# A change to a kernel

A Trainium2 kernel in Tile. Each change is traced through the code before it is run; then its result is given, and at the end why.

## The inputs

From the reference program:

~~~python
D_MODEL = 1024
BATCH = 1
SEQ = 1024
DEPTH = 2
DEC_BATCH = 1
DEC_SEQ = 32
PAST_LEN = 1024
CHUNK = 64
N_EVEN = (DEPTH + 1) // 2
N_ODD = DEPTH // 2
POOL_GROUPS = 4
POOL_WINDOWS = (2, 4, 8, 16)
POOL_WIDTH = D_MODEL // 2
POOL_GROUP_DIM = POOL_WIDTH // POOL_GROUPS
POOL_HIST = max(POOL_WINDOWS) - 1
ATT_WIDTH = D_MODEL // 2
ATT_HEADS = 8
ATT_HEAD_DIM = ATT_WIDTH // ATT_HEADS
LEFT_CHUNKS = 8
BAND = LEFT_CHUNKS * CHUNK
REL_CLIP = 128
ML_WIDTH = D_MODEL
ML_HEADS = 4
ML_HEAD_DIM = ML_WIDTH // ML_HEADS
EVEN_IN = 2 * POOL_WIDTH + 4 * ATT_WIDTH
ODD_IN = 5 * ML_WIDTH + 2 * ML_HEADS
RMS_EPS = 1e-6
LN_EPS = 1e-6
kernel_name = "chunk_pool_band_mlstm_stream"
_drawn_inputs = setup_inputs
def setup_inputs(seed: int = 0) -> dict:
    key = jax.random.key(seed)
    ks = jax.random.split(key, 20)
    nrm = jax.random.normal
    f32 = jnp.float32
    cache_rows = min(BAND, PAST_LEN)
    b_i = 0.1 * nrm(ks[16], (N_ODD, ML_HEADS), f32)
    b_f = jnp.linspace(3.0, 6.0, ML_HEADS, dtype=f32)[None, :] + 0.1 * nrm(ks[17], (N_ODD, ML_HEADS), f32)
    return {
        "x_prompt": nrm(ks[0], (BATCH, SEQ, D_MODEL), f32),
        "x_sample": nrm(ks[1], (DEC_BATCH, DEC_SEQ, D_MODEL), f32),
        "cache_pool": nrm(ks[2], (N_EVEN, DEC_BATCH, POOL_HIST, POOL_WIDTH), f32),
        "cache_k": nrm(ks[3], (N_EVEN, DEC_BATCH, cache_rows, ATT_HEADS, ATT_HEAD_DIM), f32),
        "cache_v": nrm(ks[4], (N_EVEN, DEC_BATCH, cache_rows, ATT_HEADS, ATT_HEAD_DIM), f32),
        "state_C": 0.05 * nrm(ks[5], (N_ODD, DEC_BATCH, ML_HEADS, ML_HEAD_DIM, ML_HEAD_DIM), f32),
        "state_n": 0.5 * jnp.abs(nrm(ks[6], (N_ODD, DEC_BATCH, ML_HEADS, ML_HEAD_DIM), f32)),
        "state_m": nrm(ks[7], (N_ODD, DEC_BATCH, ML_HEADS), f32),
        "norm_pre": 1.0 + 0.05 * nrm(ks[8], (DEPTH, D_MODEL), f32),
        "norm_post": 1.0 + 0.05 * nrm(ks[9], (DEPTH, D_MODEL), f32),
        "w_in_even": nrm(ks[10], (N_EVEN, D_MODEL, EVEN_IN), f32) * D_MODEL ** -0.5,
        "w_pool_mix": nrm(ks[11], (N_EVEN, POOL_GROUPS, POOL_GROUP_DIM, POOL_GROUP_DIM), f32) * POOL_GROUP_DIM ** -0.5,
        "pool_scale": 1.0 + 0.1 * nrm(ks[12], (N_EVEN, POOL_WIDTH), f32),
        "rel_bias": 0.5 * nrm(ks[13], (N_EVEN, ATT_HEADS, 2 * REL_CLIP + 1), f32),
        "w_out_even": nrm(ks[14], (N_EVEN, POOL_WIDTH + ATT_WIDTH, D_MODEL), f32) * (POOL_WIDTH + ATT_WIDTH) ** -0.5,
        "w_in_odd": nrm(ks[15], (N_ODD, D_MODEL, ODD_IN), f32) * D_MODEL ** -0.5,
        "b_gate_odd": jnp.concatenate([b_i, b_f], axis=-1),
        "mlstm_norm": 1.0 + 0.05 * nrm(ks[18], (N_ODD, ML_WIDTH), f32),
        "w_out_odd": nrm(ks[19], (N_ODD, ML_WIDTH, D_MODEL), f32) * ML_WIDTH ** -0.5,
    }
def setup_inputs(seed=0):
    import zlib
    import numpy as np
    out = dict(_drawn_inputs(seed))
    spreads = {}
    factors = {}
    for name, (base, spread) in spreads.items():
        noise = np.random.default_rng([zlib.crc32(name.encode()), seed]).standard_normal(out[name].shape)
        drawn = base * np.exp(spread * noise) if base else spread * noise
        out[name] = __import__('jax').numpy.asarray(drawn.astype(out[name].dtype))
    for name, factor in factors.items():
        out[name] = (out[name] * factor).astype(out[name].dtype)
    return out
~~~

## The kernel

This version passes the check below. Parts that the changes do not touch are left out, as marked.

~~~python
from contextlib import nullcontext
import concourse.bass as bass
import concourse.tile as tile
from concourse import bass_isa, mybir
from concourse.masks import make_identity
F32 = mybir.dt.float32
F32R = mybir.dt.float32r
AF = mybir.ActivationFunctionType
ALU = mybir.AluOpType
PSUM = bass.MemoryType.PSUM
DRAM = bass.MemoryType.DRAM
SEQ = 1024
DEC = 32
T = SEQ + DEC
GR = [(0, 384), (384, 384), (768, 288)]
NEG = -3.0e38
NPAIR = 4
NH1 = 4
NCH = 9
VW = 258
PLAN = ((("v", 1), ("q", 1), ("u", 3), ("gp", 3)), (("v", 2), ("q", 2), ("u", 2)), (("v", 3), ("q", 3), ("gp", 2)),
        (("u", 1), ("gp", 1), ("u", 0), ("gp", 0)))
def clen(c):
    return 128 if c < 8 else DEC
class Net:
# ... lines 26 to 59 left out
    def load_w(self, src, keep=None, eng=None, parts=False):
# ... lines 61 to 64 left out
        elif keep is None:
            wh = self.wp.tile([128, 8, 128], F32R, name="wh")
# ... lines 67 to 72 left out
            wr = self.wp.tile([128, 4, 128], F32, name="wr", bufs=2)
            self.wdma = nc.sync.dma_start(out=wr, in_=src[:, k]).ins
            nc.scalar.copy(out=wh[:, k], in_=wr)
            eng.tensor_tensor(out=wl[:, k], in0=wr, in1=wh[:, k].bitcast(F32), op=ALU.subtract)
        if parts:
            return (wh, wl), [lambda: part(0), lambda: part(1)]
        part(0)
        part(1)
        return wh, wl
    def mm3(self, p, w, x, ks, first, last):
        nc = self.nc
        wh, wl = w
        xh, xl = x
        for i, k in enumerate(ks):
            nc.tensor.matmul(out=p, lhsT=wh[:, k], rhs=xh[:, k], start=first and i == 0, stop=False)
            nc.tensor.matmul(out=p, lhsT=wh[:, k], rhs=xl[:, k], start=False, stop=False)
            nc.tensor.matmul(out=p, lhsT=wl[:, k], rhs=xh[:, k], start=False, stop=last and i == len(ks) - 1)
    def dense(self, w, xs, evac, groups=(0, 1, 2), pool=None):
        for gi in groups:
            s, n = GR[gi]
# ... lines 93 to 108 stand in the diff
                self.fills.pop(0)()
    def fill_all(self):
        self.fill(len(self.fills))
    def new_x(self, gi):
        n = GR[gi][1]
        xh = self.xp.tile([128, 8, n], F32R, name=f"xh{gi}")
        xl = self.xp.tile([128, 8, n], F32R, name=f"xl{gi}")
        return xh, xl
    def rnorm(self, acc, n, out, col=None, pool=None):
        self.nc.scalar.copy(out=out, in_=self.rnorm_p([acc], n, col, pool))
    def rnorm_p(self, accs, n, col=None, pool=None):
        nc = self.nc
        p = self.pn.tile([128, 512], F32, name="pm") if pool is None else pool.tile([128, 512], F32, name="pv")
        nf, rem = n // 128, n % 128
        nq = nf + (rem > 0)
        for c in range(nq):
            L = min(128, n - 128 * c)
            for i, acc in enumerate(accs):
# ... lines 127 to 129 left out
        y = self.tp.tile([128, 4], F32, name="rn_b", bufs=2) if col is None else col
# ... lines 131 to 148 left out
    def sumsq(self, acc, src, n, first, eng=None, nm="sqt"):
        nc = self.nc
        if first:
# ... lines 152 to 156 left out
    def split_x(self, x, k, src, g, eng=None, heng=None):
# ... lines 158 to 160 left out
        if g is None:
            nc.scalar.copy(out=xh[:, k], in_=src)
            eng.tensor_tensor(out=xl[:, k], in0=src, in1=xh[:, k].bitcast(F32), op=ALU.subtract)
        else:
            if heng is None:
# ... lines 166 to 170 left out
    def raw_x0(self, gi):
        s, n = GR[gi]
        xv = self.io["x"].rearrange("(k p) t -> p k t", p=128)
        if gi == 0:
            bufs = [self.lp.tile([128, 1280], F32, name="st", bufs=4) for _ in range(4)]
# ... lines 176 to 179 left out
        else:
            t = self.la.tile([128, 2, T], F32, name="qT", bufs=1)
# ... lines 182 to 205 left out
    def plain(self, dst):
        def ev(gi, s, n, p):
            self.nc.scalar.copy(out=dst[:, s:s + n], in_=p[:, :n])
        return ev
    def scaled(self, dst, sc=None):
        nc, r = self.nc, self.r0
        def ev(gi, s, n, p):
            if sc is None:
# ... lines 214 to 217 left out
        return ev
    def gated(self, dst):
        nc, r = self.nc, self.r0
        def ev(gi, s, n, p):
# ... lines 222 to 226 left out
        return ev
    def v_tokens(self, vT, pr):
        nc, io = self.nc, self.io
        vt = self.lp.tile([128, 13, 192], F32, name="vt", bufs=1)
        nc.gpsimd.memset(vt[:, :, 64:128], 2.0)
        cv = io["cv"].rearrange("(b p) c -> p b c", p=128)
        for e in range(2):
            c0 = pr * 128 + e * 64
            nc.sync.dma_start(out=vt[:, 9:13, e * 128:e * 128 + 64], in_=cv[:, :, c0:c0 + 64])
        v4 = vt.rearrange("p b (t c) -> p b t c", c=64)
        def turn(b0):
            p = self.pv.tile([128, 512], F32, name="pv") if b0 == 4 else self.pm.tile([128, 512], F32, name="pm")
            for b in range(b0, min(b0 + 4, NCH)):
                L = clen(b)
                q = p[:L, (b - b0) * 128:(b - b0) * 128 + 128]
                nc.tensor.transpose(q, vT[:, 128 * b:128 * b + L], self.ident)
                nc.scalar.mul(out=v4[:L, b, 0::2, :], in_=q.rearrange("p (t c) -> p t c", c=64), mul=self.rcol[:L, b:b + 1])
            if b0 == 8:
                for e in range(2):
                    c0 = pr * 128 + e * 64
                    cs = slice(e * 128, e * 128 + 64)
                    nc.sync.dma_start(out=io["vo"][0:512, c0:c0 + 64].rearrange("(b p) c -> p b c", p=128), in_=vt[:, 4:8, cs])
                    nc.sync.dma_start(out=io["vo"][512:544, c0:c0 + 64], in_=vt[:DEC, 8, cs])
        return vt, turn
    def stacked(self, src, nm):
        nc = self.nc
        res = []
        for e in range(2):
# ... lines 255 to 259 left out
            res.append(t)
        return res
    def swapped(self, src, nm):
        nc = self.nc
        res = []
        for e in range(2):
            t = self.lp.tile([128, SEQ], F32R, name=f"{nm}{e}", bufs=1)
            nc.scalar.copy(out=t[0:64], in_=src[e][64:128].bitcast(F32))
            nc.vector.tensor_copy(out=t[64:128], in_=src[e][0:64].bitcast(F32))
            res.append(t)
        return res
    def att_s(self, pr, e, hf, Q, KA, KB, B):
        nc = self.nc
        h = 2 * pr + e
        q0, q1 = 512 * hf, 512 * hf + 512
        far = self.far[:, h:h + 1]
# ... lines 276 to 286 stand in the diff
                for j in js:
                    a, b = max(128 * j, q0), min(128 * j + 640, q1)
                    n = b - a
                    dst = st[:, off + w:off + w + n]
                    place[j] = (dst, a, b)
                    ks = slice(128 * j, 128 * j + 128)
                    nc.tensor.matmul(out=p[:, w:w + n], lhsT=KB[e][:, ks], rhs=Q[e][:, a:b], start=True, stop=False)
                    nc.tensor.matmul(out=p[:, w:w + n], lhsT=KA[e][:, ks], rhs=Q[e][:, a:b], start=False, stop=True)
                    ra = a - 128 * j
                    m = min(max(256 - ra, 0), n)
                    if m > 0:
                        nc.vector.tensor_tensor(out=dst[:, :m], in0=p[:, w:w + m], in1=B[:, e, ra:ra + m], op=ALU.add)
                    if m < n:
                        if fars and fars[-1][1] == w + m:
                            fars[-1][1] = w + n
                        else:
                            fars.append([w + m, w + n])
                    w += n
                for a, b in fars:
                    nc.scalar.activation(out=st[:, off + a:off + b], in_=p[:, a:b], func=AF.Identity, bias=far)
                for j in js:
                    dst, a, b = place[j]
                    if b - 128 * j == 640:
                        nc.gpsimd.memset(dst[0:64, b - a - 64:b - a], NEG)
                off += w
        def soft():
            mx = self.lp.tile([128, 512], F32, name="mx", bufs=2)
            if hf == 0:
                nc.vector.tensor_copy(out=mx[:, 0:128], in_=place[0][0][:, 0:128])
                nc.vector.tensor_tensor(out=mx[:, 128:512], in0=place[0][0][:, 128:512], in1=place[1][0], op=ALU.max)
                rest = [2, 3]
            else:
                nc.vector.tensor_tensor(out=mx, in0=place[3][0], in1=place[4][0], op=ALU.max)
                rest = [2, 1, 0, 5, 6, 7]
            for j in rest:
                dst, a, b = place[j]
                nc.vector.tensor_tensor(out=mx[:, a - q0:b - q0], in0=mx[:, a - q0:b - q0], in1=dst, op=ALU.max)
            mb = self.lp.tile([128, 512], F32, name="mb", bufs=1)
            nc.gpsimd.partition_all_reduce(mb, mx, 128, bass_isa.ReduceOp.max)
            for st, js in tiles:
                for j in js:
# ... lines 328 to 338 stand in the diff
        pv = self.pv.tile([128, 512], F32, name="pv")
        order = [0, 1, 2, 3] if hf == 0 else [3, 2, 1, 0, 4, 5, 6, 7]
        for i, j in enumerate(order):
            dst, a, b = place[j]
            nc.tensor.matmul(out=pv[:, a - q0:b - q0], lhsT=vt[:, j, 64 * e:64 * e + 128], rhs=dst,
                             start=(i == 0), stop=(i == len(order) - 1))
        self.att_take(e, pv, *od, 512)
    def att_take(self, e, pv, o, d, n):
        nc = self.nc
        own, other = slice(64 * e, 64 * e + 64), slice(64 - 64 * e, 128 - 64 * e)
        nc.scalar.copy(out=o[own, :n], in_=pv[own, :n])
        nc.scalar.copy(out=d[own, :n], in_=pv[other, :n])
    def att_new(self):
        o = self.lq.tile([128, 512], F32, name="ro", bufs=1)
        d = self.lq.tile([128, 512], F32, name="rg", bufs=1)
        return o, d
    def att_out(self, pr, od, q0, q1, gate):
        nc = self.nc
        n = q1 - q0
        o, d = od
        nc.gpsimd.tensor_tensor(out=o[:, :n], in0=o[:, :n], in1=gate[:, q0:q1], op=ALU.mult)
        nc.vector.reciprocal(out=d[:, :n], in_=d[:, :n])
# ... lines 361 to 367 stand in the diff
        qd = self.lp.tile([128, 2, DEC], F32, name="qd", bufs=1)
        nc.gpsimd.memset(qd, 0.0)
        kn = self.lp.tile([128, DEC], F32, name="kn", bufs=1)
        nc.vector.tensor_copy(out=kn, in_=kT[:, SEQ:T])
        for e in range(2):
            nc.vector.tensor_copy(out=qd[64 * e:64 * e + 64, e], in_=qT[64 * e:64 * e + 64, SEQ:T])
        box = {}
        def scores():
            p = self.ps.tile([128, 512], F32, name="ps")
            p5 = p[:, 0:320].rearrange("p (b e t) -> p b e t", b=5, e=2)
            for b in range(4):
                nc.tensor.matmul(out=p5[:, b], lhsT=ck[:, 128 * b:128 * b + 128], rhs=qd, start=True, stop=True)
            nc.tensor.matmul(out=p5[:DEC, 4], lhsT=kn, rhs=qd, start=True, stop=True)
            ss = self.lp.tile([128, 5, 2, DEC], F32, name="ss", bufs=1)
            nc.gpsimd.memset(ss[:, 4], NEG)
            for e in range(2):
                h = 2 * pr + e
                nc.scalar.activation(out=ss[:, 0:3, e], in_=p5[:, 0:3, e], func=AF.Identity, bias=self.far[:, h:h + 1])
            nc.vector.tensor_tensor(out=ss[:, 3], in0=p5[:, 3], in1=B[:, :, 128:128 + DEC], op=ALU.add)
            nc.vector.tensor_tensor(out=ss[:DEC, 4], in0=p5[:DEC, 4], in1=B[:DEC, :, 0:DEC], op=ALU.add)
            m = self.lp.tile([128, 2, DEC], F32, name="sm", bufs=1)
            mb = self.lp.tile([128, 2, DEC], F32, name="smb", bufs=1)
            nc.vector.tensor_reduce(out=m, in_=ss.rearrange("p b e t -> p e t b"), axis=mybir.AxisListType.X, op=ALU.max)
            nc.gpsimd.partition_all_reduce(mb, m, 128, bass_isa.ReduceOp.max)
            for b in range(5):
                nc.vector.tensor_tensor(out=ss[:, b], in0=ss[:, b], in1=mb, op=ALU.subtract)
# ... lines 394 to 400 stand in the diff
            for e in range(2):
                c0 = 127 * e
                for b in range(5):
                    kn_ = 128 if b < 4 else DEC
                    blk = 9 + b if b < 4 else 8
                    nc.tensor.matmul(out=pv[:, e], lhsT=ss[:kn_, b, e], rhs=vt[:kn_, blk, c0:c0 + 65], start=(b == 0), stop=(b == 4))
# ... lines 407 to 418 stand in the diff
        L = 15 + SEQ + 15 + DEC
        tmp = self.la.tile([128, 2, L], F32, name="qT", bufs=1)
        src = u
        sh = 1
        i = 0
        lo = 0
        while sh < w:
            dst = tmp[:, i % 2]
            lo += sh
            nc.gpsimd.tensor_tensor(out=dst[:, lo:L], in0=src[:, lo:L], in1=src[:, lo - sh:L - sh], op=ALU.add)
            src = dst
            sh *= 2
            i += 1
        nc.vector.tensor_tensor(out=src[:, 15:15 + w - 1], in0=src[:, 15:15 + w - 1], in1=self.cnt[:, g, :w - 1], op=ALU.mult)
        for a, n in ((15, SEQ), (30 + SEQ, DEC)):
            nc.vector.scalar_tensor_tensor(out=u[:, a:a + n], in0=src[:, a:a + n], scalar=1.0 / w, in1=u[:, a:a + n],
                                           op0=ALU.mult, op1=ALU.subtract)
    def pool_mix(self, g, u, gate):
# ... lines 437 to 443 stand in the diff
                    o = 15 if a < SEQ else 30
                    nc.tensor.matmul(out=p[:, a - s:b - s], lhsT=wm, rhs=u[:, o + a:o + b], start=True, stop=True)
            mo = gate[:, s:s + n]
# ... lines 447 to 464 stand in the diff
            return self.scaled(box["kT"])
# ... lines 466 to 481 stand in the diff
        KB = self.swapped(KA, "kb")
        B = self.lp.tile([128, 2, 256], F32, name="B", bufs=1)
        for e in range(2):
# ... lines 485 to 536 stand in the diff
        U, Qc, Kc, Vc, GP, GA = 0, 4, 8, 12, 16, 20
        base = dict(u=U, gp=GP, v=Vc, q=Qc)
        seq = [Vc, Qc]
        for pr in range(NPAIR):
            seq += [Kc + pr, GA + pr] + [base[f] + g for f, g in PLAN[pr]]
        self.weng = nc.gpsimd
        wv, vparts = self.load_w(w0[seq[0]], parts=True)
        wq, qparts = self.load_w(w0[seq[1]], parts=True)
        self.wq = []
        nxt = [2]
        def take(want):
            assert seq[nxt[0]] == want
            if not self.wq:
                self.wq.append(self.load_w(w0[want]))
            nxt[0] += 1
            if nxt[0] < len(seq):
                self.wq.append(self.load_w(w0[seq[nxt[0]]], None, self.weng))
            return self.wq.pop(0)
        self.r0 = self.tp.tile([128, T], F32, name="r", bufs=1)
        self.rcol = self.cp.tile([128, NCH], F32, name="rcol")
        xs = {}
        raws = {}
        def load(gi):
            raws[gi], loads, cuts = self.raw_x0(gi)
            xs[gi] = self.new_x(gi)
            extra = {0: vparts[0], 1: qparts[0], 3: vparts[1], 4: qparts[1]} if gi == 0 else {}
            for i, f in enumerate(loads):
                f()
                for k in range(*cuts[i]):
                    self.split_x(xs[gi], k, raws[gi][k], self.g_pre[0], None, nc.vector if gi == 0 and k % 2 else None)
                if i in extra:
                    extra[i]()
        def norm(gi):
            s, n = GR[gi]
# ... lines 571 to 573 left out
            self.rnorm(acc[:, :n], n, self.r0[:, s:s + n], self.rcol[:, 3 * gi:3 * gi + 3],
                       self.pv if gi == 1 else None)
        vrow, qrow = self.row(), self.row()
        evv, evq = self.plain(vrow), self.scaled(qrow, 0.125)
        def qdense(gi):
            p = self.ps.tile([128, 512], F32, name="ps")
            self.mm3(p[:, :GR[gi][1]], wq, xs[gi], range(8), True, True)
            return p
        load(0)
        s, n = GR[0]
        pv = self.pd.tile([128, 512], F32, name="pd")
        pq = self.ps.tile([128, 512], F32, name="ps")
        for k in range(8):
            self.mm3(pv[:, :n], wv, xs[0], [k], k == 0, k == 7)
            self.mm3(pq[:, :n], wq, xs[0], [k], k == 0, k == 7)
        evv(0, s, n, pv)
        load(1)
        self.consts2()
        self.dense(wv, xs, evv, (1,))
# ... lines 593 to 597 left out
        evq(1, *GR[1], pq)
        self.dense(wv, xs, evv, (2,))
        pq = qdense(2)
        norm(2)
        evq(2, *GR[2], pq)
        self.bias_table()
        self.mix = self.dr.tile([1024, T], F32, name="mix")
        self.cnt = self.cp.tile([128, 4, 15], F32, name="cnt")
        for g in range(4):
            w = 2 << g
            for t in range(w - 1):
                nc.gpsimd.memset(self.cnt[:, g, t:t + 1], float(w) / (t + 1))
        self.fills = []
        rows = {("v", 0): vrow, ("q", 0): qrow}
        pools = {}
        def do_v(pr):
# ... lines 614 to 625 stand in the diff
                u = self.lq.tile([128, 15 + SEQ + 15 + DEC], F32, name="u", bufs=1)
                pools["u", g] = u
                nc.gpsimd.memset(u[:, 0:15], 0.0)
                nc.sync.dma_start(out=u[:, 15 + SEQ:30 + SEQ], in_=io["cpT"][c0:c0 + 128])
                def ev(gi, s, n, p):
                    for a, b in ((s, min(s + n, SEQ)), (max(s, SEQ), s + n)):
                        if a < b:
                            o = 15 if a < SEQ else 30
                            nc.vector.tensor_tensor(out=u[:, o + a:o + b], in0=p[:, a - s:b - s], in1=self.r0[:, a:b], op=ALU.mult)
                return ev
            def after():
                u = pools["u", g]
# ... lines 638 to 659 stand in the diff
        self.late = {0: pools["gp", 0]}
        yield
    def out_proj(self, wsrc, gpost, late, resid, finish, ytiles=(), nx0=4, nopen=2, end=False, w2=2, anchor=None):
        nc = self.nc
        tc = self.tc
        mv = self.mix.rearrange("(k p) t -> p k t", p=128)
        early = [k for k in range(8) if k not in late]
        steps = []
        ws = []
        ytiles = list(ytiles)
        for gi in range(3):
            s, n = GR[gi]
            x = self.new_x(gi)
            for k in early + list(late):
                if k in late:
                    src = late[k][:, s:s + n]
                else:
                    xr = self.tp.tile([128, 384], F32, name="xr", bufs=2)
# ... lines 678 to 680 left out
                with tc.issue_after(anchor) if gi and anchor is not None else nullcontext():
# ... lines 682 to 685 left out
            def evac(m, p):
                if gi == 0 and ytiles:
                    y = ytiles.pop(0)
                else:
                    y = self.lp.tile([128, 384], F32, name="y", bufs=11)
                ys.append(y)
                if end and gi == 2 and m == 7:
                    sq = self.tp.tile([128, 384], F32, name="sqt", bufs=2)
                    nc.scalar.activation(out=sq[:, :n], in_=p, func=AF.Square)
                    accs.append(sq[:, :n])
# ... lines 696 to 698 left out
            batches = [list(range(nopen))] + [[m] for m in range(nopen, 8)] if gi == 0 else [[m] for m in range(8)]
            for ms in batches:
                opened = []
                for m in ms:
                    while gi == 0 and len(ws) <= min(ms[-1] + 1, 7):
                        i = len(ws)
                        ws.append(self.load_w(wsrc[i], None if i < 2 else w2 if i == 2 else i))
# ... lines 706 to 708 left out
                    p = (self.pn.tile([128, 512], F32, name="pm") if gi == 0 and m == 3 and end else self.pd.tile([128, 512], F32, name="pd"))[:, :n]
                    self.mm3(p, w, x, early, True, False)
                    opened.append((m, w, p))
                for m, w, p in opened:
                    self.mm3(p, w, x, list(late), False, True)
                    evac(m, p)
                for _ in range(2):
                    if steps:
                        steps.pop(0)()
            while steps:
                steps.pop(0)()
            if end and gi == 2:
# ... lines 721 to 732 left out
            steps = [lambda k=k, one=one: one(k) for k in range(8)]
        return steps
    def out_last(self, ys, accs, resid, s, n, finish):
        nc = self.nc
        x0 = []
        for k in range(8):
            t = self.lp.tile([128, 384], F32, name="x0", bufs=8)
            nc.sync.dma_start(out=t[:, :n], in_=resid[128 * k:128 * k + 128, s:s + n])
            x0.append(t[:, :n])
# ... lines 742 to 748 left out
        nc, wp = self.nc, self.wp
        wr = wp.tile([128, 8, 64], F32, name="wr", bufs=2)
        nc.sync.dma_start(out=wr, in_=self.io["w1g"])
        wh = wp.tile([128, 8, 128], F32R, name="wh")
# ... lines 753 to 755 left out
    def gate_rows(self, xs, wh, gr, gis):
        nc, io, lp = self.nc, self.io, self.lp
        for gi in gis:
            s, n = GR[gi]
            xh, xl = xs[gi]
            p = self.pd.tile([128, 512], F32, name="pd")
# ... lines 762 to 770 left out
        nc, io, lp = self.nc, self.io, self.lp
# ... lines 772 to 780 left out
        def small(nm, bufs=1):
# ... lines 782 to 852 left out
    def tokens(self, src, dst, lo, off):
        nc = self.nc
        for c0, nc_, L in ((0, 4, 128), (4, 4, 128), (8, 1, DEC)):
# ... lines 856 to 859 left out
            d = dst[:L, c0:c0 + nc_, off:off + 128]
            nc.scalar.copy(out=d, in_=q)
            if lo is not None:
                nc.vector.tensor_tensor(out=lo[:L, c0:c0 + nc_, off:off + 128], in0=q, in1=d.bitcast(F32), op=ALU.subtract)
    def head_qkv(self, h, take, xs, first=None):
        nc, lp = self.nc, self.lp
        qT = first or self.la.tile([128, 2, T], F32, name="qT", bufs=1)
        for d in range(2):
            if first is None:
                self.dense(take(), xs, self.scaled(qT[:, d]))
        kT = lp.tile([128, 2, T], F32, name="kT", bufs=1)
# ... lines 871 to 876 left out
        for d in range(2):
            self.dense(take(), xs, self.scaled(kT[:, d], 1.0 / 16))
            self.tokens(kT[:, d], K, None, 128 * d)
        for d in range(2):
            vT = self.la.tile([128, T], F32, name="row", bufs=2)
            self.dense(take(), xs, self.scaled(vT))
            self.tokens(vT, Vh, Vl, 128 * d)
        return qT, kT, K, (Vh, Vl)
    def split(self, nm, shape, bufs):
        return [self.lp.tile(shape, F32R, name=nm + x, bufs=bufs) for x in ("h", "l")]
    def mmv(self, p, a, v, first, last):
        nc = self.nc
        (ah, al), (vh, vl) = a, v
        nc.tensor.matmul(out=p, lhsT=ah, rhs=vh, start=first, stop=False)
        nc.tensor.matmul(out=p, lhsT=ah, rhs=vl, start=False, stop=False)
        nc.tensor.matmul(out=p, lhsT=al, rhs=vh, start=False, stop=last)
    def head_mix(self, h, qT, kT, K, V):
        nc, io, lp = self.nc, self.io, self.lp
        num = lp.tile([128, NCH, 257], F32, name="num", bufs=1)
        nc.gpsimd.memset(num[:, 8], 0.0)
        st = lp.tile([128, NCH, 6], F32, name="bst", bufs=1)
# ... lines 898 to 904 left out
        for c in range(NCH):
# ... lines 906 to 915 left out
            D = lp.tile([128, 128], F32, name="D", bufs=3)
            nc.scalar.activation(out=D[:L, :L], in_=Mb[:L], func=AF.Exp, scale=-1.0, bias=self.ct[:L, c, h:h + 1])
            self.causal(D[:L, :L], L)
            ps = self.ps.tile([128, 512], F32, name="ps")
            for d in range(2):
                nc.tensor.matmul(out=ps[:L, :L], lhsT=kT[:, d, t], rhs=qT[:, d, t], start=(d == 0), stop=(d == 1))
            S = lp.tile([128, 128], F32, name="S", bufs=2)
            Sp = [x[:L, :L] for x in self.split("S", [128, 128], 2)]
            nc.vector.tensor_tensor(out=S[:L, :L], in0=ps[:L, :L], in1=D[:L, :L], op=ALU.mult)
            nc.scalar.copy(out=Sp[0], in_=S[:L, :L])
            nc.vector.tensor_tensor(out=Sp[1], in0=S[:L, :L], in1=Sp[0].bitcast(F32), op=ALU.subtract)
            pn = self.pv.tile([128, 512], F32, name="pv")[:L, 0:VW]
            self.mmv(pn, Sp, v, True, C is None)
            if C is not None:
                qa = lp.tile([128, 2, 128], F32, name="qa", bufs=2)
                qp = [x[:, :, :L] for x in self.split("qa", [128, 2, 128], 2)]
                for d in range(2):
                    nc.gpsimd.tensor_tensor(out=qa[:, d, :L], in0=qT[:, d, t], in1=Ab, op=ALU.mult)
# ... lines 934 to 938 left out
            nc.vector.bn_stats(out=st[:, c], in_=num[:, c, 0:256])
            nc.vector.bn_aggr(out=mv[:, c], in_=st[:, c])
            wK = [x[:L] for x in self.split("wK", [128, 256], 2)]
            nc.scalar.mul(out=wK[0], in_=K[:L, c], mul=D[:L, L - 1:L])
            nc.vector.scalar_tensor_tensor(out=wK[1], in0=K[:L, c], scalar=D[:L, L - 1:L], in1=wK[0].bitcast(F32),
                                           op0=ALU.mult, op1=ALU.subtract)
            Cn = lp.tile([128, 2, VW], F32, name="C", bufs=2)
            for d in range(2):
# ... lines 947 to 949 left out
                if C is None:
# ... lines 951 to 961 left out
    def head_out(self, h, num, mv, box):
        nc, lp = self.nc, self.lp
# ... lines 964 to 977 left out
        for c0 in range(0, NCH, 2):
            cs = range(c0, min(c0 + 2, NCH))
            p = self.pv.tile([128, 512], F32, name="pv")
            pr = p.rearrange("p (d t) -> p d t", d=2)
            w = 0
            for c in cs:
# ... lines 984 to 986 left out
                for d in range(2):
                    nc.tensor.transpose(pr[:, d, w:w + L], hn[:L, 128 * d:128 * d + 128], self.ident[:L, :L])
                w += L
            for d in range(2):
                z = box["z", d][:, 128 * c0:128 * c0 + w]
                nc.vector.scalar_tensor_tensor(out=z, in0=pr[:, d, :w], scalar=self.qgain[:, 2 * h + d:2 * h + d + 1],
                                               in1=z, op0=ALU.mult, op1=ALU.mult)
            end = 128 * c0 + w
            if h < 3:
                for a, n in GR:
                    if done <= a and a + n <= end:
                        done = a + n
                        for d in range(2):
                            m0 = 256 * h + 128 * d
                            nc.sync.dma_start(out=self.mix[m0:m0 + 128, a:a + n], in_=box["z", d][:, a:a + n])
    def head_gate(self, h, take, xs, box):
        nc, lp, r = self.nc, self.lp, self.r0
        for d in range(2):
            def make_o(d=d):
                to = lp.tile([128, T], F32, name="go", bufs=1)
                box["o", d] = to
# ... lines 1008 to 1012 left out
            def make_z(d=d):
# ... lines 1014 to 1016 left out
                box["z", d] = z
                ev = self.gated(z)
                to = box["o", d]
                def ev_z(gi, s, n, p):
                    ev(gi, s, n, p)
# ... lines 1022 to 1024 left out
            self.later(take, xs, make_o)
            self.later(take, xs, make_z)
    def layer1(self):
# ... lines 1028 to 1033 left out
        def take():
            nxt[0] += 1
            return self.load_w(w1[seq[nxt[0] - 1]])
        self.fills = []
        self.late = {}
        xs, first = yield take
        for h in range(NH1):
            ops = self.head_qkv(h, take, xs, first if h == 0 else None)
            box = {}
            self.head_gate(h, take, xs, box)
            mixed = self.head_mix(h, *ops)
            self.fill_all()
            self.head_out(h, *mixed, box)
        yield
    def run(self):
        tc, nc, io = self.tc, self.nc, self.io
        with tc.tile_pool(name="cp", bufs=1) as self.cp, tc.tile_pool(name="xp", bufs=1) as self.xp, \
                tc.tile_pool(name="wp", bufs=2) as self.wp, tc.tile_pool(name="tp", bufs=2) as self.tp, \
                tc.tile_pool(name="dr", bufs=1, space=DRAM) as self.dr, \
                tc.tile_pool(name="pd", bufs=3, space=PSUM) as self.pd, \
# ... lines 1054 to 1059 left out
            def fin0(gi, k, y):
                s, n = GR[gi]
# ... lines 1062 to 1069 left out
            def fin1(gi, k, y):
                s, n = GR[gi]
                nc.sync.dma_start(out=io["y"][128 * k:128 * k + 128, s:s + n], in_=y)
            with tc.tile_pool(name="la", bufs=1, reuse_waits="tile") as self.la:
                with tc.tile_pool(name="lq", bufs=1, reuse_waits="tile") as self.lq:
                    l0 = self.layer0()
                    with tc.tile_pool(name="lp0", bufs=1, reuse_waits="tile") as self.lp, tc.tile_pool(name="ps", bufs=3, reuse_waits="tile", space=PSUM) as self.ps, \
                            tc.tile_pool(name="pv", bufs=1, reuse_waits="tile", space=PSUM) as self.pv:
                        next(l0)
                    with tc.tile_pool(name="lp0b", bufs=1, reuse_waits="tile") as self.lp, tc.tile_pool(name="pn", bufs=2, reuse_waits="tile", space=PSUM) as self.pn:
                        next(l0)
                        r1 = self.tp.tile([128, T], F32, name="r", bufs=1)
                        yb = self.la.tile([128, 5, 384], F32, name="qT", bufs=1)
                        yc = self.lq.tile([128, 2, 384], F32, name="u", bufs=1)
                        yt = [yb[:, i] for i in range(5)] + [yc[:, i] for i in range(2)]
                        steps = self.out_proj(io["w0o"], self.g_post[0], self.late, io["x"], fin0, yt)
                        self.r0 = r1
                        l1 = self.layer1()
                        take = next(l1)
                        q0 = self.la.tile([128, 2, T], F32, name="qT", bufs=1)
                        ws = [take(), take()]
                        steps.pop(0)()
                        for d in range(2):
                            self.dense(ws[d], x1, self.scaled(q0[:, d]), (0, 1))
                        for f in steps:
# ... lines 1095 to 1097 left out
                with tc.tile_pool(name="lp1", bufs=1, reuse_waits="tile") as self.lp, tc.tile_pool(name="ps", bufs=2, reuse_waits="tile", space=PSUM) as self.ps, \
                        tc.tile_pool(name="pv", bufs=2, reuse_waits="tile", space=PSUM) as self.pv:
# ... lines 1100 to 1104 left out
                with tc.tile_pool(name="lp1b", bufs=1, reuse_waits="tile") as self.lp, tc.tile_pool(name="pn1", bufs=2, reuse_waits="tile", space=PSUM) as self.pn:
                    q = self.la.tile([128, 2, T], F32, name="qT", bufs=1)
# ... lines 1107 to 1152 left out
def kernel(**inputs):
# ... lines 1154 to 1159 left out
    for name, a in arrays.items():
        io[name] = nc.dram_tensor(f"in_{name}", a.shape, mybir.dt.from_np(a.dtype), kind="ExternalInput").ap()
    for name, shape in OUTS.items():
        io[name] = nc.dram_tensor(f"out_{name}", shape, F32, kind="ExternalOutput").ap()
# ... lines 1164 to 1168 left out
~~~

## The check

Each version is built for the chip and then run in the instruction-level simulator with its race detector on. The run must end, and the outputs must be finite and agree with the reference within bounds. A version can fail by a data race, a semaphore race, a deadlock, NaN or inf, wrong values, a read of memory that it has not written, or a refusal by the build. The simulator fills memory that was never written with NaN and refuses most reads of bytes that still belong to an earlier tile. Tile gives a tile its slot at its first write; tiles of one tag take their slots in the order in which the code first writes them, while other ready work may be reordered; a deadlock over slots is found when the kernel is built.

## Change 1, to the kernel above

~~~diff
--- before.py
+++ after.py
@@ -93,16 +93,32 @@
             p = self.pd.tile([128, 512], F32, name="pd") if pool is None else pool.tile([128, 512], F32, name="ps")
             self.mm3(p[:, :n], w, xs[gi], range(8), True, True)
             evac(gi, s, n, p)
-    def later(self, take, xs, make, after=None):
+    def later(self, take, xs, make, after=None, fine=False):
         box = {}
+        def begin():
+            box["w"] = take()
+            box["ev"] = make()
         def step(gi):
             if gi == 0:
-                box["w"] = take()
-                box["ev"] = make()
+                begin()
             self.dense(box["w"], xs, box["ev"], (gi,))
             if gi == 2 and after is not None:
                 after()
-        self.fills += [lambda gi=gi: step(gi) for gi in range(3)]
+        def piece(gi, k):
+            s, n = GR[gi]
+            if k == 0:
+                if gi == 0:
+                    begin()
+                box["p"] = self.pd.tile([128, 512], F32, name="pd")
+            self.mm3(box["p"][:, :n], box["w"], xs[gi], [k], k == 0, k == 7)
+            if k == 7:
+                box["ev"](gi, s, n, box["p"])
+                if gi == 2 and after is not None:
+                    after()
+        if fine:
+            self.fills += [lambda gi=gi, k=k: piece(gi, k) for gi in range(3) for k in range(8)]
+        else:
+            self.fills += [lambda gi=gi: step(gi) for gi in range(3)]
     def fill(self, n=1):
         for _ in range(n):
             if self.fills:
@@ -276,11 +292,14 @@
         place = {}
         tiles = []
         banks = (((0,), (1, 3), (2,)),) if hf == 0 else (((0, 2), (3,), (1,)), ((4,), (5, 7), (6,)))
-        def scores(group):
-            st = self.lp.tile([128, 1280], F32, name="st", bufs=4)
-            tiles.append((st, [j for js in group for j in js]))
-            off = 0
-            for js in group:
+        off = 0
+        def scores(group, i):
+            nonlocal off
+            if i == 0:
+                tiles.append((self.lp.tile([128, 1280], F32, name="st", bufs=4), [j for js in group for j in js]))
+                off = 0
+            st = tiles[-1][0]
+            for js in group[i:i + 1]:
                 p = self.ps.tile([128, 512], F32, name="ps")
                 w = 0
                 fars = []
@@ -328,11 +347,11 @@
                     dst, a, b = place[j]
                     nc.vector.tensor_tensor(out=dst, in0=dst, in1=mb[:, a - q0:b - q0], op=ALU.subtract)
                 nc.scalar.activation(out=st, in_=st, func=AF.Exp)
-        def step(i):
-            scores(banks[i])
-            if i == len(banks) - 1:
+        def step(b, i):
+            scores(banks[b], i)
+            if b == len(banks) - 1 and i == 2:
                 soft()
-        return place, [lambda i=i: step(i) for i in range(len(banks))]
+        return place, [lambda b=b, i=i: step(b, i) for b in range(len(banks)) for i in range(3)]
     def att_pv(self, e, hf, place, vt, od):
         nc = self.nc
         q0 = 512 * hf
@@ -361,7 +380,7 @@
         nc.vector.tensor_tensor(out=o[:, :n], in0=o[:, :n], in1=d[:, :n], op=ALU.mult)
         r0 = 512 + 128 * pr
         nc.sync.dma_start(out=self.mix[r0:r0 + 128, q0:q1], in_=o[:, :n])
-    def att_sample(self, pr, qT, kT, vt, B, gate):
+    def att_sample(self, pr, qT, kT, own, B):
         nc, io = self.nc, self.io
         ck = self.lp.tile([128, 512], F32, name="ck", bufs=1)
         nc.sync.dma_start(out=ck, in_=io["ckT"][128 * pr:128 * pr + 128, :])
@@ -394,7 +413,7 @@
             nc.scalar.activation(out=ss, in_=ss, func=AF.Exp)
             box["ss"] = ss
         def values():
-            ss = box["ss"]
+            ss, vt = box["ss"], own["vt"]
             o = self.lp.tile([DEC, 2, 64], F32, name="so", bufs=1)
             rec = self.lp.tile([DEC, 2], F32, name="srec", bufs=1)
             pv = self.pv.tile([128, 512], F32, name="pv")[:DEC, 0:130].rearrange("p (e c) -> p e c", e=2)
@@ -407,12 +426,15 @@
                 v0, d0 = (0, 64) if e == 0 else (1, 0)
                 nc.vector.reciprocal(out=rec[:, e:e + 1], in_=pv[:, e, d0:d0 + 1])
                 nc.vector.tensor_scalar(out=o[:, e], in0=pv[:, e, v0:v0 + 64], scalar1=rec[:, e:e + 1], scalar2=None, op0=ALU.mult)
+            box["o"] = o
+        def turn():
+            o, gate = box["o"], own["gate"]
             p = self.ps.tile([128, 512], F32, name="ps")
             nc.tensor.transpose(p[:, :DEC], o.rearrange("p e c -> p (e c)"), self.ident[:DEC, :DEC])
             mo = self.lp.tile([128, DEC], F32, name="smo", bufs=1)
             nc.vector.tensor_tensor(out=mo, in0=p[:, :DEC], in1=gate[:, SEQ:T], op=ALU.mult)
             nc.sync.dma_start(out=self.mix[512 + 128 * pr:640 + 128 * pr, SEQ:T], in_=mo)
-        return scores, values
+        return scores, (values, turn)
     def pool_sums(self, g, u):
         nc, io = self.nc, self.io
         w = 2 << g
@@ -437,7 +459,7 @@
         nc, io = self.nc, self.io
         wm = self.lq.tile([128, 128], F32, name="wm", bufs=1)
         nc.sync.dma_start(out=wm, in_=io["wmix"][g])
-        for s, n in GR:
+        def piece(s, n):
             p = self.pm.tile([128, 512], F32, name="pm")
             for a, b in ((s, min(s + n, SEQ)), (max(s, SEQ), s + n)):
                 if a < b:
@@ -447,18 +469,23 @@
             nc.vector.scalar_tensor_tensor(out=mo, in0=p[:, :n], scalar=self.hscale[:, g:g + 1], in1=mo, op0=ALU.mult, op1=ALU.mult)
             if g != 0:
                 nc.sync.dma_start(out=self.mix[128 * g:128 * g + 128, s:s + n], in_=mo)
-    def dense_steps(self, n):
-        for _ in range(n):
-            if not self.fills:
-                return
+        return [lambda s=s, n=n: piece(s, n) for s, n in GR]
+    def along(self, events, n=999):
+        events = sorted(events, key=lambda e: e[0])
+        i = 0
+        while i < n and self.fills:
+            while events and events[0][0] <= i:
+                events.pop(0)[1]()
             self.fill()
+            i += 1
             for d in self.due:
                 d[0] -= 1
             while self.due and self.due[0][0] < 0:
                 self.due.pop(0)[1]()
+        for e in events:
+            e[1]()
     def pair(self, pr, take, xs, rows, do, before, Kc, GA):
-        nc, D = self.nc, self.dense_steps
-        kT = None
+        nc = self.nc
         box = {}
         def make_k():
             box["kT"] = self.row()
@@ -466,16 +493,10 @@
         def make_ga():
             box["gate"] = self.lp.tile([128, T], F32, name="ga", bufs=1)
             return self.gated(box["gate"])
-        D(99)
         qT = rows["q", pr]
         Q = self.stacked(qT, "qa")
-        self.later(lambda: take(Kc + pr), xs, make_k)
-        self.later(lambda: take(GA + pr), xs, make_ga)
-        before = list(before)
-        D(1)
-        if before:
-            before.pop(0)()
-        D(2)
+        self.later(lambda: take(Kc + pr), xs, make_k, fine=True)
+        self.along([(8, f) for f in before[:1]])
         kT = box["kT"]
         nc.sync.dma_start(out=self.io["ko"][128 * pr:128 * pr + 128], in_=kT[:, 512:T])
         KA = self.stacked(kT, "ka")
@@ -485,52 +506,37 @@
             src = self.ext[2 * pr + e, 0:1, 128:129]
             nc.sync.dma_start(out=B[:, e], in_=bass.AP(tensor=src.tensor, offset=src.offset, ap=[[383, 128], [1, 256]]))
         nc.gpsimd.memset(B[64:128, :, 0:64], NEG)
-        D(2)
-        if before:
-            before.pop(0)()
-        vt, turn = self.v_tokens(rows["v", pr], pr)
-        D(1)
-        gate = box["gate"]
-        s_scores, s_values = self.att_sample(pr, qT, kT, vt, B, gate)
+        self.later(lambda: take(GA + pr), xs, make_ga, fine=True)
+        ev = [(14, f) for f in before[1:]]
+        def values():
+            box["vt"], turn = self.v_tokens(rows["v", pr], pr)
+            box["turn"] = turn
+            turn(0)
+        s_scores, s_values = self.att_sample(pr, qT, kT, box, B)
+        ev += [(10, s_scores), (17, values), (20, lambda: box["turn"](4))]
+        self.along(ev)
+        gate, vt = box["gate"], box["vt"]
         for f, g in PLAN[pr]:
             do[f](g)
-        n = len(self.fills)
-        def S(e, hf):
-            return self.att_s(pr, e, hf, Q, KA, KB, B)
-        p00, s00 = S(0, 0)
-        p01, s01 = S(1, 0)
-        p10, s10 = S(0, 1)
-        p11, s11 = S(1, 1)
-        s_scores()
-        s00[0]()
-        turn(0)
-        turn(4)
-        D(1)
-        s01[0]()
-        turn(8)
-        D(1)
-        s10[0]()
-        D(1)
-        s10[1]()
-        D(1 if n == 9 else 2)
-        od0 = self.att_new()
-        self.att_pv(0, 0, p00, vt, od0)
-        D(1)
-        self.att_pv(1, 0, p01, vt, od0)
-        self.att_out(pr, od0, 0, 512, gate)
-        s11[0]()
-        D(1)
-        s11[1]()
-        D(1)
-        s_values()
-        box["od"] = None
-        def first():
-            box["od"] = self.att_new()
-            self.att_pv(0, 1, p10, vt, box["od"])
-        def second():
-            self.att_pv(1, 1, p11, vt, box["od"])
-            self.att_out(pr, box["od"], 512, 1024, gate)
-        return [first, second]
+        end = pr == NPAIR - 1
+        place, ev = {}, []
+        for e, hf, at in ((0, 0, 1), (1, 0, 8), (0, 1, 16), (1, 1, 46 if end else 54)):
+            place[e, hf], steps = self.att_s(pr, e, hf, Q, KA, KB, B)
+            ev += [(at + 2 * i, f) for i, f in enumerate(steps)]
+        ev.append((4, lambda: box["turn"](8)))
+        od = {}
+        def pv(e, hf):
+            if e == 0:
+                od[hf] = self.att_new()
+            self.att_pv(e, hf, place[e, hf], vt, od[hf])
+            if e == 1:
+                self.att_out(pr, od[hf], 512 * hf, 512 * hf + 512, gate)
+        ev += [(36 if end else 42, lambda: pv(0, 0)), (44 if end else 50, lambda: pv(1, 0))]
+        ev += [(62 + 5 * i, f) for i, f in enumerate(s_values)]
+        if end:
+            ev += [(72, lambda: pv(0, 1)), (95, lambda: pv(1, 1))]
+        self.along(ev)
+        return [lambda: pv(0, 1), lambda: pv(1, 1)]
     def layer0(self):
         nc, io, tc = self.nc, self.io, self.tc
         w0 = io["w0"]
@@ -614,12 +620,12 @@
             def make():
                 rows["v", pr] = self.row()
                 return self.plain(rows["v", pr])
-            self.later(lambda: take(Vc + pr), xs, make)
+            self.later(lambda: take(Vc + pr), xs, make, fine=True)
         def do_q(pr):
             def make():
                 rows["q", pr] = self.row()
                 return self.scaled(rows["q", pr], 0.125)
-            self.later(lambda: take(Qc + pr), xs, make)
+            self.later(lambda: take(Qc + pr), xs, make, fine=True)
         def do_u(g):
             c0 = 128 * g
             def make():
@@ -638,22 +644,20 @@
                 nc.sync.dma_start(out=io["uo"][c0:c0 + 128, 0], in_=u[:, SEQ:15 + SEQ])
                 nc.sync.dma_start(out=io["uo"][c0:c0 + 128, 1], in_=u[:, 30 + SEQ + 17:30 + SEQ + 32])
                 self.pool_sums(g, u)
-            self.later(lambda: take(U + g), xs, make, after)
+            self.later(lambda: take(U + g), xs, make, after, True)
         def do_gp(g):
             def make():
                 pools["gp", g] = self.lq.tile([128, T], F32, name="gp", bufs=1)
                 return self.gated(pools["gp", g])
             self.later(lambda: take(GP + g), xs, make,
-                       lambda: self.due.append([0 if g == 0 else 2, lambda: self.pool_mix(g, pools["u", g], pools["gp", g])]))
+                       lambda: self.due.extend([(0, 6, 20, 20)[g] + 4 * i * (g > 0), f] for i, f in
+                                               enumerate(self.pool_mix(g, pools["u", g], pools["gp", g]))), True)
         self.due = []
         last = []
+        do = dict(u=do_u, gp=do_gp, v=do_v, q=do_q)
         with tc.manual_schedule(engines={mybir.EngineType.PE}):
             for pr in range(NPAIR):
-                last = self.pair(pr, take, xs, rows, dict(u=do_u, gp=do_gp, v=do_v, q=do_q), last, Kc, GA)
-            self.dense_steps(2)
-            last[0]()
-            self.dense_steps(99)
-            last[1]()
+                last = self.pair(pr, take, xs, rows, do, last, Kc, GA)
             while self.due:
                 self.due.pop(0)[1]()
         yield
~~~

### Trace

1. Hunks in diff order.
- `later`: gains `begin`, `piece(gi, k)` and `fine`; 24 fills per dense instead of 3; PSUM tag `pd`.
- `att_s`: one group member per call, `nonlocal off`; tags `st`, `ps`; steps become 3 (hf 0) or 6 (hf 1).
- `att_sample`: takes dict `own`; `values` splits into `values` and `turn`; tags `so`, `ps`, `pv`, `smo`.
- `pool_mix`: returns three pieces; tags `pm`, `wm`, and `u`, `gp` live longer.
- `dense_steps` becomes `along`, with events by fill index.
- `pair`: new placement of everything; tags `ga`, `vt`, `B`, `ro`, `rg`, `st`, `row`.
- `layer0`: `fine=True`, `due` entries (0, 6, 20, 20), tail loop shortened.

2. `piece` accumulation. For gi 0, k 0: `begin()` then a new `pd`, and `mm3(..., [k], k == 0, k == 7)`. In `mm3`, `start=first and i == 0` is true only at k 0's first matmul; `stop=last and i == len(ks) - 1` only at k 7's last. k 1 to 6 give start False. Other matmuls run between pieces, but in different PSUM tiles; live tiles do not share a bank, so no other start clears this bank's bits (the Trainium skill's PSUM page: a first matmul clears the whole bank in its quadrants). The sum is the same 24 matmuls as `range(8)`.

3. Weight order. `take` asserts `seq[nxt[0]] == want`. Fills drain in order K, GA, then `PLAN[pr]`; each `begin` runs at that dense's fill 0. `seq` is Kc, GA, PLAN per pair: the assertion holds. One preload ahead, tag `wh`, 2 slots: the next weight needs only the dense before the current one finished, and all its PE work is earlier.

4. `att_s`. hf 0 has one bank of three groups; hf 1 two of three: `range(3)` fits. hf 0: i 0 sets off 0, j 0 is 512 wide, off 512; (1,3) is 384+128, off 1024; (2) is 256, off 1280. All of `st` is written before `Exp` on all of it. hf 1 bank 0: j 0 is 128 wide (512..640), j 2 is 384 (512..896), total 512; j 3 is 512; j 1 is 256: 1280. Bank 1: j 4 512, (5,7) 384+128, j 6 256: 1280. `off` resets only at i 0, and steps of one `att_s` keep order. `soft` runs at the last b with i 2, so `place` is complete.

5. Slots of `st` (4). First writes per pair: A at event 1, B at 8, C and D at 16 and 22, then E and F at 54 and 60 (46 and 52 at the end). `pv(0, 0)` is at 42 (36) and `pv(1, 0)` at 50 (44), so A and B are released by PE work before E and F. C, D leave at the next pair's event 8, E, F at its event 14 of the second `along`; A of the next pair is later still. The slots suffice.

6. Does the old gate trap the PE? `ga` has one slot; the new gate's first write is the evacuation after GA fill 7, while `before[1]`, which reads the old gate in `att_out`, comes at event 14. By fill 14 GA holds two of three `pd` tiles (gi 0 and gi 1). PE never needs a third before `pv(1, 1)`, so its matmuls issue, `att_out` reads, and the slot frees. The scheduler may place the waiting evacuation after that work because only PE is manual. The wait closes.

7. `vt`, one slot: `v_tokens` runs at 17, after the last reader at 14. `turn(0)` at 17, `turn(4)` at 20, `turn(8)` at 4 of the third `along`: blocks 0–8 all written before `pv(0, 0)` and before `values` at 62 reads block 8 and cached blocks 9–12. `turn(8)` also writes out `vo`. New `v` row's first write is fill 7, after `turn(8)` has read the old one, an easier order than before; `row`'s slot count is left out.

8. Names. `values` reads `own["vt"]`, set at 17; `turn` reads `own["gate"]`, made by GA fill 0, and `box["o"]` from 62, at 67. `so` is fully written, e 0 and 1. The pair's inner box and the sample's box are separate dicts, linked by `own`. `gate, vt = box[...]` follows the second `along`. In pair 0 `before` is `[]`; both slices are empty.

9. PSUM `pv`, one slot: users in PE order are `pv(0,1)`, `pv(1,1)`, `turn(4)`, `pv(0,0)`, `pv(1,0)`, `values`. Each is evacuated by copies or reciprocals that depend on nothing later on PE. `ro`, `rg`: od[0] ends at event 50 (44), od[1] starts in the next pair or at 72. `att_out` follows both halves, so both 64-partition halves of `o` and `d` are written.

10. The `u` slot under the pool delay. Pair 3: u1 is fills 0–23, gp1 24–47, u0 48–71, gp0 72–95. At fill 47 `due` gets 6, 10, 14, decremented at once to 5, 9, 13; pieces run after fills 53, 57 and 61. u0's memset, cpT DMA and evacuation want the same slot from fill 48. Does PE stop before 61? u0 gi 0 ends at 55 and keeps its `pd`; gi 1 opens a second at 56; the third opens only at 64. Two tiles are held when the last mix issues, so u1 is released and u0 proceeds. The (1,1) scores in between use `ps` and do not touch u0; the next weights are not needed before 72.

11. Other mixes: g 3 ends with pair 0's last fill; 20, 24, 28 become 19, 23, 27 and fire after K fill 20, GA fill 0 and GA fill 4 of pair 1; u2 begins at PLAN fill 48. g 2 likewise ends in pair 3 before u1. g 0 has delay 0 and all three fire after fill 95, before the yield. `extend([..., f] for ...)` yields lists, so `d[0] -= 1` is legal. `wm` has one writer at a time: its loads come at gp ends, with all older mixes issued.

12. Event coverage. Pairs 1 and 2 have 72 fills, last event 67; pairs 0 and 3 have 96, last 95; leftovers run after the loop anyway. At the end pair, (1,1) soft is at 56 and `pv(1, 1)` at 95; nothing is computed twice because the returned list is then unused. Q, KA, KB and B are rewritten at the next pair's start, after all score matmuls (at most 64).

13. `head_gate` still calls `later(take, xs, make_o)`: coarse path, `begin()` at gi 0. No new tag or size appears, so space does not grow.

14. Weighing: no fault found. The riskiest new access is u0's write into the slot whose u1 readers now run as late as fill 61; it closes because `box["p"]` opens a third `pd` only at fill 64, with `pd` at `bufs=3`. Remaining risk lies in unseen slot counts for `row` and `pm`. Forecast: the check is expected to pass.

Verdict before the run: it passes the check (chance of passing: 85 in 100).

### Result

The version passed the check. It also gave the right result on a Trainium2 chip.

## Why change 1 passed

A near version deadlocked:

~~~text
DeadlockException: Deadlock detected!
Tile u_3680 (needed by I-3681, InstMemset from kernel.py::634) is waiting for a slot of tag 'u' (without tag= or offset=, a tile's tag is its name) of pool 'lq' (bufs=1); all of that tag's slots are held by u_3320.
Tile wm_3963 (needed by I-3964, InstDMACopy from kernel.py::461) is waiting for a slot of tag 'wm' (without tag= or offset=, a tile's tag is its name) of pool 'lq' (bufs=1); all of that tag's slots are held by wm_3662.
Tile xr_3998 (needed by I-3999, InstDMACopy from kernel.py::683) is waiting for a slot of tag 'xr' (without tag= or offset=, a tile's tag is its name) of pool 'tp' (bufs=2); all of that tag's slots are held by xr_3990, xr_3994.
[cut]
~~~

From that version to this one:

~~~diff
--- before.py
+++ after.py
@@ -651,5 +651,5 @@
                 return self.gated(pools["gp", g])
             self.later(lambda: take(GP + g), xs, make,
-                       lambda: self.due.extend([0 if g == 0 else 20 + 4 * i, f] for i, f in
+                       lambda: self.due.extend([(0, 6, 20, 20)[g] + 4 * i * (g > 0), f] for i, f in
                                                enumerate(self.pool_mix(g, pools["u", g], pools["gp", g]))), True)
         self.due = []
~~~

The weak place is pair 3, where tag `u` has one slot. u0 (`PLAN` fills 48–71) needs it while gp1's mix pieces still read u1. The code's rule: PE is under `manual_schedule`, so PE order is written order, and a `pd` tile is freed only by its evacuation. u0's evacuations write `u` and so wait for u1's last reader.

Here `(0, 6, 20, 20)[g] + 4 * i * (g > 0)` gives g 1 delays 6, 10, 14. gp1 ends at fill 47, so the pieces issue after fills 53, 57 and 61. u0 holds at most two of three `pd` tiles then; its third opens at 64, and a fourth is first wanted at 72.

The near version's `20 + 4 * i` gives 20, 24, 28: fills 67, 71 and 75. At 72 gp0 needs a fourth `pd` while u0 holds all three, and the piece at 75 stands behind it on PE. The message agrees: `u_3680`, needed by a memset, waits for `u_3320`, and `wm_3963` for `wm_3662`. That `pd` closes the cycle is likely, since the printed part does not name it. That deadlock is found while building, so nothing reached a chip; the passing version also gave the right result on one.

The trace in hindsight. Step 10 decided it: fills 53, 57, 61 and two `pd` tiles held recount correctly. PE would in fact stop only at 72, where a fourth tile is wanted, so the margin is wider than the step shows.

Step 11 is false in "fire after K fill 20, GA fill 0 and GA fill 4": 19, 23, 27 remain after the last gp fill, so they fire after K fill 19, K fill 23 and GA fill 3. u2 and u1 still start later.

Step 12's "pairs 0 and 3 have 96, last 95" is false for pair 0, whose last event is 67.

Steps 7 and 14 rest on left-out slot counts (`row`, `pm`); the pass settles them for this version.

To carry over. When a manually ordered PE stream delays the last reader of a one-slot tile, count, from the next writer's matmuls up to that reader, the PSUM tiles of the tag that stay held because their evacuation waits for that reader, and any further one that PE wants before that reader, one of a dense behind that writer included, against the pool's `bufs`.
